# Rework of the kernel's tail: the last 256 tokens of the second feed-forward are computed token-major with a fused norm, and the output layout becomes a flat matrix

A Trainium2 kernel in Tile, reviewed for correctness before it was run.

## The reference

~~~python
import math
import jax, jax.numpy as jnp
from jax import lax
import numpy as np
D_MODEL = 1024
BATCH = 1
SEQ = 1024
DEPTH = 1
CHUNK = 64
N_META = 16
BLOCK = math.gcd(N_META, CHUNK)
N_MIXERS = 2
N_LAYERS_A = (DEPTH + N_MIXERS - 1) // N_MIXERS
N_LAYERS_B = DEPTH // N_MIXERS
EPS = 1e-6
D_FF = 2816
A_HEADS = 8
A_DK = D_MODEL // 2 // A_HEADS
A_DV = D_MODEL // A_HEADS
A_CONV = 4
A_QK = A_HEADS * A_DK
A_V = A_HEADS * A_DV
A_COLS = 2 * A_QK + 2 * A_V + 2 * A_HEADS
B_HEADS = 8
B_DK = 128
B_DV = D_MODEL // B_HEADS
B_F = B_HEADS * B_DK
B_I = B_HEADS * B_DV
B_COLS = 2 * B_F + 2 * B_I
kernel_name = 'hybrid_mlstm_hgrn2_macaron_trunk'
def rmsnorm(x, g):
    xf = x.astype(jnp.float32)
    y = xf * lax.rsqrt(jnp.mean(xf * xf, axis=-1, keepdims=True) + EPS)
    return (y * g.astype(jnp.float32)).astype(x.dtype)
def swiglu(x, w_in, w_out):
    gu = x @ w_in
    return (jax.nn.silu(gu[..., :D_FF]) * gu[..., D_FF:]) @ w_out
def causal_conv(x, w, b):
    kw, c = w.shape
    y = lax.conv_general_dilated(x, w[:, None, :].astype(x.dtype), window_strides=(1,),
                                 padding=[(kw - 1, 0)], dimension_numbers=('NWC', 'WIO', 'NWC'),
                                 feature_group_count=c)
    return y + b.astype(y.dtype)
def to_blocks(x):
    bsz, t = x.shape[0], x.shape[1]
    x = x.reshape((bsz, t // BLOCK, BLOCK) + x.shape[2:])
    return jnp.swapaxes(jnp.moveaxis(x, 1, 0), 2, 3)
def from_blocks(x):
    nb, bsz, h, l, d = x.shape
    x = jnp.moveaxis(jnp.swapaxes(x, 2, 3), 0, 1)
    return x.reshape(bsz, nb * l, h * d)
def mlstm_scan(q, k, v, ig, lf):
    _, bsz, nh, l, dk = q.shape
    dv = v.shape[-1]
    causal = jnp.tril(jnp.ones((l, l), dtype=bool))
    def step(carry, xs):
        c_prev, n_prev, m_prev = carry
        qb, kb, vb, ib, fb = xs
        bcum = jnp.cumsum(fb, axis=-1)
        dmat = jnp.where(causal, bcum[..., :, None] - bcum[..., None, :] + ib[..., None, :], -jnp.inf)
        g_inter = bcum + m_prev[..., None]
        m = jnp.maximum(g_inter, jnp.max(dmat, axis=-1))
        w_intra = jnp.exp(dmat - m[..., None])
        w_inter = jnp.exp(g_inter - m)
        s = jnp.einsum('bhld,bhsd->bhls', qb, kb) * w_intra
        num = jnp.einsum('bhls,bhsv->bhlv', s, vb) + w_inter[..., None] * jnp.einsum('bhvd,bhld->bhlv', c_prev, qb)
        den = jnp.sum(s, axis=-1) + w_inter * jnp.einsum('bhd,bhld->bhl', n_prev, qb)
        hb = num / jnp.maximum(jnp.abs(den), jnp.exp(-m))[..., None]
        b_last = bcum[..., -1]
        g_state = b_last[..., None] - bcum + ib
        m_new = jnp.maximum(b_last + m_prev, jnp.max(g_state, axis=-1))
        w_s = jnp.exp(g_state - m_new[..., None])
        decay = jnp.exp(b_last + m_prev - m_new)
        c_new = decay[..., None, None] * c_prev + jnp.einsum('bhsv,bhsd->bhvd', vb * w_s[..., None], kb)
        n_new = decay[..., None] * n_prev + jnp.einsum('bhs,bhsd->bhd', w_s, kb)
        return (c_new, n_new, m_new), hb
    init = (jnp.zeros((bsz, nh, dv, dk), jnp.float32), jnp.zeros((bsz, nh, dk), jnp.float32),
            jnp.zeros((bsz, nh), jnp.float32))
    _, hs = lax.scan(step, init, (q, k, v, ig, lf))
    return hs
def hgrn2_scan(q, k, v, lf):
    _, bsz, nh, l, dk = q.shape
    dv = v.shape[-1]
    causal = jnp.tril(jnp.ones((l, l), dtype=bool))
    def step(s_prev, xs):
        qb, kb, vb, fb = xs
        bcum = jnp.cumsum(fb, axis=-2)
        rel = jnp.where(causal[:, :, None], bcum[..., :, None, :] - bcum[..., None, :, :], -jnp.inf)
        a = jnp.sum(qb[..., :, None, :] * jnp.exp(rel) * kb[..., None, :, :], axis=-1)
        o = jnp.einsum('bhls,bhsv->bhlv', a, vb) + jnp.einsum('bhld,bhdv->bhlv', qb * jnp.exp(bcum), s_prev)
        b_last = bcum[..., -1, :]
        s_new = jnp.exp(b_last)[..., None] * s_prev + jnp.einsum(
            'bhsd,bhsv->bhdv', kb * jnp.exp(b_last[..., None, :] - bcum), vb)
        return s_new, o
    _, os_ = lax.scan(step, jnp.zeros((bsz, nh, dk, dv), jnp.float32), (q, k, v, lf))
    return os_
def mlstm_mixer(u, w_in, conv_w, conv_b, gate_b, w_out):
    bsz, t, _ = u.shape
    z = u @ w_in
    qk = jax.nn.silu(causal_conv(z[..., :2 * A_QK], conv_w, conv_b))
    v = z[..., 2 * A_QK:2 * A_QK + A_V]
    og = z[..., 2 * A_QK + A_V:2 * A_QK + 2 * A_V]
    gates = z[..., 2 * A_QK + 2 * A_V:].astype(jnp.float32) + gate_b.astype(jnp.float32)
    q = qk[..., :A_QK].reshape(bsz, t, A_HEADS, A_DK).astype(jnp.float32) * (A_DK ** -0.5)
    k = qk[..., A_QK:].reshape(bsz, t, A_HEADS, A_DK).astype(jnp.float32)
    v = v.reshape(bsz, t, A_HEADS, A_DV).astype(jnp.float32)
    ig = gates[..., :A_HEADS]
    lf = jax.nn.log_sigmoid(gates[..., A_HEADS:])
    hs = mlstm_scan(to_blocks(q), to_blocks(k), to_blocks(v), to_blocks(ig), to_blocks(lf))
    y = from_blocks(hs).astype(u.dtype) * jax.nn.sigmoid(og)
    return y @ w_out
def hgrn2_mixer(u, w_in, f_bias, lower_bound, g_norm, w_out):
    bsz, t, _ = u.shape
    z = u @ w_in
    q = jax.nn.silu(z[..., :B_F])
    fpre = z[..., B_F:2 * B_F].astype(jnp.float32) + f_bias.astype(jnp.float32)
    i_in = z[..., 2 * B_F:2 * B_F + B_I]
    g = z[..., 2 * B_F + B_I:]
    lf = jnp.logaddexp(jnp.log(lower_bound), jnp.log1p(-lower_bound) + jax.nn.log_sigmoid(fpre))
    k = (1.0 - lower_bound) * jax.nn.sigmoid(-fpre)
    q = q.reshape(bsz, t, B_HEADS, B_DK).astype(jnp.float32)
    k = k.reshape(bsz, t, B_HEADS, B_DK)
    lf = lf.reshape(bsz, t, B_HEADS, B_DK)
    v = i_in.reshape(bsz, t, B_HEADS, B_DV).astype(jnp.float32)
    o = hgrn2_scan(to_blocks(q), to_blocks(k), to_blocks(v), to_blocks(lf))
    y = from_blocks(o).astype(u.dtype) * jax.nn.sigmoid(g)
    return rmsnorm(y, g_norm) @ w_out
def setup_inputs(seed: int = 0) -> dict:
    key = jax.random.key(seed)
    ks = jax.random.split(key, 16)
    f32 = jnp.float32
    x = jax.random.normal(ks[0], (BATCH, SEQ, D_MODEL), f32)
    meta_tokens = jax.random.normal(ks[1], (N_META, D_MODEL), f32)
    norm_gains = 1.0 + 0.1 * jax.random.normal(ks[2], (DEPTH, 6, D_MODEL), f32)
    ffn_w_in = jax.random.normal(ks[3], (DEPTH, 2, D_MODEL, 2 * D_FF), f32) * D_MODEL ** -0.5
    ffn_w_out = jax.random.normal(ks[4], (DEPTH, 2, D_FF, D_MODEL), f32) * D_FF ** -0.5
    a_w_in = jax.random.normal(ks[5], (N_LAYERS_A, D_MODEL, A_COLS), f32) * D_MODEL ** -0.5
    a_conv_w = jax.random.normal(ks[6], (N_LAYERS_A, A_CONV, 2 * A_QK), f32) * A_CONV ** -0.5
    a_conv_b = 0.01 * jax.random.normal(ks[7], (N_LAYERS_A, 2 * A_QK), f32)
    i_bias = 0.1 * jax.random.normal(ks[8], (N_LAYERS_A, A_HEADS), f32)
    f_bias_a = jnp.linspace(3.0, 6.0, A_HEADS, dtype=f32)[None, :] + 0.1 * jax.random.normal(ks[9], (N_LAYERS_A, A_HEADS), f32)
    a_gate_b = jnp.concatenate([i_bias, f_bias_a], axis=-1)
    a_w_out = jax.random.normal(ks[10], (N_LAYERS_A, A_V, D_MODEL), f32) * A_V ** -0.5
    b_w_in = jax.random.normal(ks[11], (N_LAYERS_B, D_MODEL, B_COLS), f32) * D_MODEL ** -0.5
    b_f_bias = 0.1 * jax.random.normal(ks[12], (N_LAYERS_B, B_F), f32)
    b_lb_raw = 0.5 * jax.random.normal(ks[13], (DEPTH, B_F), f32)
    b_g_norm = 1.0 + 0.1 * jax.random.normal(ks[14], (N_LAYERS_B, B_I), f32)
    b_w_out = jax.random.normal(ks[15], (N_LAYERS_B, B_I, D_MODEL), f32) * B_I ** -0.5
    return {'x': x, 'meta_tokens': meta_tokens, 'norm_gains': norm_gains, 'ffn_w_in': ffn_w_in,
            'ffn_w_out': ffn_w_out, 'a_w_in': a_w_in, 'a_conv_w': a_conv_w, 'a_conv_b': a_conv_b,
            'a_gate_b': a_gate_b, 'a_w_out': a_w_out, 'b_w_in': b_w_in, 'b_f_bias': b_f_bias,
            'b_lb_raw': b_lb_raw, 'b_g_norm': b_g_norm, 'b_w_out': b_w_out}
def reference(x, meta_tokens, norm_gains, ffn_w_in, ffn_w_out, a_w_in, a_conv_w, a_conv_b, a_gate_b,
              a_w_out, b_w_in, b_f_bias, b_lb_raw, b_g_norm, b_w_out):
    bsz = x.shape[0]
    meta = jnp.broadcast_to(meta_tokens[None].astype(x.dtype), (bsz, N_META, D_MODEL))
    h = jnp.concatenate([meta, x], axis=1)
    sm = jax.nn.softmax(b_lb_raw.astype(jnp.float32), axis=0)
    lb_all = jnp.cumsum(sm, axis=0) - sm[0]
    for i in range(DEPTH):
        gn = norm_gains[i]
        h = h + 0.5 * rmsnorm(swiglu(rmsnorm(h, gn[0]), ffn_w_in[i, 0], ffn_w_out[i, 0]), gn[1])
        u = rmsnorm(h, gn[2])
        j = i // N_MIXERS
        if i % N_MIXERS == 0:
            y = mlstm_mixer(u, a_w_in[j], a_conv_w[j], a_conv_b[j], a_gate_b[j], a_w_out[j])
        else:
            y = hgrn2_mixer(u, b_w_in[j], b_f_bias[j], lb_all[i], b_g_norm[j], b_w_out[j])
        h = h + rmsnorm(y, gn[3])
        h = h + 0.5 * rmsnorm(swiglu(rmsnorm(h, gn[4]), ffn_w_in[i, 1], ffn_w_out[i, 1]), gn[5])
    return h[:, N_META:]
_drawn_inputs = setup_inputs
def setup_inputs(seed=0):
    import zlib
    import numpy as np
    out = dict(_drawn_inputs(seed))
    spreads = {}
    factors = {'a_conv_b': 3.946}
    for name, (base, spread) in spreads.items():
        noise = np.random.default_rng([zlib.crc32(name.encode()), seed]).standard_normal(out[name].shape)
        drawn = base * np.exp(spread * noise) if base else spread * noise
        out[name] = __import__('jax').numpy.asarray(drawn.astype(out[name].dtype))
    for name, factor in factors.items():
        out[name] = (out[name] * factor).astype(out[name].dtype)
    return out
~~~

## The kernel before

This version passed the check below.

Parts that the change does not touch are left out, as marked.

~~~python
from collections import deque
from contextlib import ExitStack
import numpy as np
import concourse.bass as bass
import concourse.tile as tile
from concourse import mybir
from concourse._compat import with_exitstack
F32 = mybir.dt.float32
F32R = mybir.dt.float32r
I32 = mybir.dt.int32
AF = mybir.ActivationFunctionType
ALU = mybir.AluOpType
PSUM = bass.MemoryType.PSUM
DRAM = bass.MemoryType.DRAM
P = 128
KT = 8
D = 1024
NF = 22
NMETA = 16
T = 1040
HEADS = 8
DK = 64
EPS = 1e-6
VW = 260
SL = 520
PASSES = ((0, 0), (0, 1), (1, 0))
class Half:
    def __init__(self, i, n, meta=0, s0=0):
        self.i, self.n, self.meta, self.s0 = i, n, meta, s0
        self.subs = [(0, n)] if n <= 512 else [(0, n // 2), (n // 2, n - n // 2)]
    def part(self, s0, n):
        return Half(self.i, n, 0, self.s0 + s0)
@with_exitstack
def trunk(ctx: ExitStack, tc: tile.TileContext, xa, xb, w1, w2, wqk, wv, wog, wo, par, cst, out):
    nc = tc.nc
    vec, act, pool, pe, sp = nc.vector, nc.scalar, nc.gpsimd, nc.tensor, nc.sync
    cp = ctx.enter_context(tc.tile_pool(name="cp", bufs=1))
    xp = ctx.enter_context(tc.tile_pool(name="xp", bufs=1))
    wr = ctx.enter_context(tc.tile_pool(name="wr", bufs=4))
    wc = ctx.enter_context(tc.tile_pool(name="wc", bufs=7))
    tp = ctx.enter_context(tc.tile_pool(name="tp", bufs=8))
    st = ctx.enter_context(tc.tile_pool(name="st", bufs=2))
    big = ctx.enter_context(tc.tile_pool(name="big", bufs=1, space=PSUM))
    small = ctx.enter_context(tc.tile_pool(name="small", bufs=4, space=PSUM))
    dram = ctx.enter_context(tc.tile_pool(name="dram", bufs=1, space=DRAM))
    def stage(name, bufs=1):
        es = ExitStack()
        return es, es.enter_context(tc.tile_pool(name=name, bufs=bufs, reuse_waits="tile"))
    A, B = Half(0, 528, NMETA), Half(1, 512, 0)
    C, E = Half(0, 512), Half(1, 512)
    def slot(i, name):
        return xp.tile([P, 8 * 528], F32R, name=name, tag=f"s{i}")
    def operand(i, name):
        return slot(i, name).rearrange("p (s k n) -> p s k n", s=2, k=4)
    def block(i, name):
        return slot(i, name).bitcast(F32).rearrange("p (k n) -> p k n", k=KT)
    R, xh = [None, None], [None, None]
    pk = cp.tile([P, 104], F32, name="pk")
    gains = pk[:, 0:48].rearrange("p (i k) -> p i k", k=KT)
    convw = pk[:, 48:80].rearrange("p (j k) -> p j k", k=KT)
    convb = pk[:, 80:88]
    ident = cp.tile([P, P], F32, name="ident")
    ones = cp.tile([P, 1], F32, name="ones")
    rn = [cp.tile([P, h.n], F32, name=f"rn{h.i}") for h in (A, B)]
    vec.memset(ones, 1.0)
    act.activation(cp.tile([P, 1], F32, name="table"), ones, AF.Silu)
    h1 = [dram.tile([P, KT, 512], F32, name=f"h1_{i}") for i in range(2)]
    h2 = [dram.tile([P, KT, 512], F32, name=f"h2_{i}") for i in range(2)]
    ad = [dram.tile([NF, P, 528], F32, name=f"a_{i}") for i in range(2)]
    hd = dram.tile([NF, 2, P, 528], F32, name="hd")
    xn = dram.tile([P, KT, 512], F32, name="xn")
    vd = dram.tile([9, P, D], F32, name="vd")
    ogd = dram.tile([8, P, KT, P], F32, name="ogd")
    def tmp(name):
        return tp.tile([P, 532], F32, name=name, tag="tmp")
    turn = [0]
    def bank(name, i=None):
        if i is None:
            i = turn[0]
        turn[0] = 1 - i
        return big.tile([P, 1024], F32, name=name, tag=f"b{i}")
    tasks = deque()
    def tick(n=1):
        for _ in range(n):
            while tasks:
                try:
                    next(tasks[0])
                    break
                except StopIteration:
                    tasks.popleft()
    def finish():
        while tasks:
            tick()
    def split_w(src, name):
        n = src.shape[-1]
        t = wc.tile([P, 2, SL], F32R, name=name, tag="w")
        act.copy(t[:, 0, :n], src)
        vec.tensor_tensor(t[:, 1, :n], src, t[:, 0, :n].bitcast(F32), ALU.subtract)
        return t
    def raw_w(src, name):
        t = wr.tile([P, 2 * SL], F32, name=f"{name}_raw", tag="raw")[:, : src.shape[-1]]
        sp.dma_start(t, src)
        return t
    class Plain:
# ... lines 105 to 111 left out
        def fetch(self):
            n = self.src.shape[-1]
            self.raw = wr.tile([P, 2 * SL], F32, name=f"{self.name}_raw", tag="raw")[:, :n]
# ... lines 115 to 118 left out
    class Pair:
        def __init__(self, li, f, sums):
            self.li, self.f, self.name, self.sums = li, f, f"w1j_{li}_{f}", sums
            self.made = {}
        def fetch(self):
            self.g, self.u = (raw_w(w1[self.li, self.f, :, j], f"{self.name}_{j}") for j in range(2))
        def part(self, q):
# ... lines 126 to 128 left out
            if q not in self.made:
# ... lines 130 to 135 left out
                t = self.made[q] = self.sums.tile([P, 512], F32, name=f"{self.name}_s{q}", tag=f"s{q}")
                vec.tensor_tensor(t, a, b, ALU.add if q == 5 else ALU.subtract)
            return self.made[q]
    REST = (6, 7, 5, 4, 3)
# ... lines 140 to 150 left out
    AHEAD = 5
    order, fetched, ready = deque(), deque(), deque()
    held, limit = [0, 0], [4]
    def fetch():
        while order and held[0] + order[0].raws <= limit[0]:
# ... lines 156 to 158 left out
            fetched.append(e)
    def next_w():
        while True:
            fetch()
# ... lines 163 to 171 left out
    SEGS = [range(14, 22), range(0, 8), range(8, 14)]
    TILES = [f for fs in SEGS for f in fs]
    def ffn_order(li, sums):
        for f in TILES:
            order.append(Plain(w1[li, f, :, 0], f"w1a_{li}_{f}", 2 if li == 0 and f == TILES[0] else 1))
        for f in TILES:
            pair = Pair(li, f, sums)
            order.extend(Product(pair, q) for q in REST)
    def down_order(li, b, fs, tag=""):
        c = slice(fs[0] * P, (fs[-1] + 1) * P)
        order.extend(Plain(w2[li, d, :, c], f"w2{tag}_{li}_{b.i}_{fs[0]}_{d}") for d in range(KT))
    def qkv_order(i):
        order.extend(Plain(wqk[c], f"wqk{i}_{c}") for c in (4, 5, 6, 7, 0, 1, 2, 3))
    def v_order(i, parts):
        order.extend(Plain(wv[g, j], f"wv{i}_{g}_{j}") for g in parts for j in range(2))
    def sq_order(w, nm):
# ... lines 188 to 194 left out
    def rstd(src, n, scale, name, ret, fast=False, r=None, lag=0, fine=False):
# ... lines 196 to 213 left out
        ps = small.tile([P, 512], F32, name=f"{name}_ms", tag="ps")
        for j, (_, _, w0) in enumerate(win):
            pe.matmul(ps[:, j : j + 1], lhsT=acc[:, w0 : w0 + 128], rhs=ones, start=True, stop=True)
        v = st.tile([P, 8], F32, name=f"{name}_v", tag="v")
        y = st.tile([P, 8], F32, name=f"{name}_y", tag="y")
        t = st.tile([P, 8], F32, name=f"{name}_t", tag="t")
# ... lines 220 to 223 left out
        for _ in range(3):
            vec.scalar_tensor_tensor(t, y, -0.5, y, ALU.mult, ALU.mult)
            vec.tensor_tensor(t, t, v, ALU.mult)
            vec.scalar_tensor_tensor(y, t, 1.5, y, ALU.add, ALU.mult)
        if scale != 1.0:
            vec.tensor_scalar(y, y, scale, None, ALU.mult)
        for _ in range(1 if fast else 3):
            yield
        if r is None:
            r = tmp(f"{name}_r")
        for j in range(0, nw, 4):
            pb = small.tile([P, 512], F32, name=f"{name}_rb{j}", tag="ps")
            part = win[j : j + 4]
            for jj, (t0, m, w0) in enumerate(part):
                pe.matmul(
                    pb[:, jj * 128 : jj * 128 + m],
                    lhsT=y[:, j + jj : j + jj + 1].to_broadcast([P, P]),
                    rhs=ident[:, t0 - w0 : t0 - w0 + m],
                    start=True,
                    stop=True,
                )
            a, b = part[0][0], part[-1][0] + part[-1][1]
            act.copy(r[:, a:b], pb[:, : b - a])
        ret.append(r)
        yield
    def split_to(dst_hi, dst_lo, src):
        act.copy(dst_hi, src)
        vec.tensor_tensor(dst_lo, src, dst_hi.bitcast(F32), ALU.subtract)
    def chain(b, gi, scale, res, spill, name, held=None):
        rs, n = R[b.i], b.n
        m = min(n, 512)
        ret = []
        fine = held is not None
        yield from rstd(lambda k: rs[:, k, :n], n, scale, name, ret)
        r = ret[0]
        h = {}
        def fetch_h(k):
            if fine and k < KT:
                h[k] = held[0][:, k]
            elif k < KT:
                h[k] = tmp(f"{name}_h{k}")
                pool.dma_start(h[k][:, :n], res[:, k, :n])
        fetch_h(0)
        fetch_h(1)
        yield
        def step(k):
            h0 = h.pop(k)
            y = rs[:, k, :n]
            vec.scalar_tensor_tensor(y, y, gains[:, gi, k : k + 1], r[:, :n], ALU.mult, ALU.mult)
            if fine:
                yield
            vec.tensor_tensor(y, y, h0[:, :n], ALU.add)
            if k % 2:
                pool.dma_start(spill[b.i][:, k - 1 : k + 1], rs[:, k - 1 : k + 1, n - m : n])
            fetch_h(k + 2)
            if fine:
                yield
            return y
        def whole(k):
            for _ in step(k):
                pass
            return rs[:, k, :n]
        yield from rstd(step if fine else whole, n, 1.0, f"{name}p", [], False, rn[b.i], 1, fine)
    def split_x(b, gi, dst, ks, name, keep=None):
        n, r = b.n, rn[b.i]
        for k in ks:
            t = tmp(f"{name}_x{k}")
            vec.scalar_tensor_tensor(t[:, :n], R[b.i][:, k, :n], gains[:, gi, k : k + 1], r[:, :n], ALU.mult, ALU.mult)
            if keep is not None:
                pool.dma_start(keep[:, k], t[:, :n])
            split_to(dst[:, 0, k % 4, :n], dst[:, 1, k % 4, :n], t[:, :n])
            yield
    def last_norm(b, gi, scale, res, name, fast, queue=None):
        rs, n, e = R[b.i], b.n, b.s0 + b.n
        ret = []
        yield from rstd(lambda k: rs[:, k, b.s0 : e], n, scale, name, ret, fast)
        r = ret[0]
        for k in range(KT):
            y = rs[:, k, b.s0 : e]
            if fast:
                act.activation(y, y, AF.Copy, scale=gains[:, gi, k : k + 1])
        for k in (0, 1, 2, 3, 4, 7, 5, 6) if fast else range(KT):
            y = rs[:, k, b.s0 : e]
            if fast:
                (pool if k == 7 else vec).tensor_tensor(y, y, r[:, :n], ALU.mult)
            else:
                vec.scalar_tensor_tensor(y, y, gains[:, gi, k : k + 1], r[:, :n], ALU.mult, ALU.mult)
            (pool if fast and k in (0, 2, 7) else vec).tensor_tensor(y, y, res(k), ALU.add)
            if not fast:
                queue.dma_start(out[b.i, :, k, b.s0 : e], y)
            elif k in (1, 3, 5, 6):
                j = k - k % 2
                (act if k % 4 == 1 else sp).dma_start(
                    out[b.i, :, j : j + 2, b.s0 : e], rs[:, j : j + 2, b.s0 : e])
            yield
    def shaped(t, n):
        return t[:, :n].rearrange("p (s c) -> p s c", s=2) if n > 512 else t[:, :n]
    def product(ps, w, x, m, first):
        for k in range(4):
            for pi, (wp_, xp_) in enumerate(PASSES):
                for s in range(2):
                    pe.matmul(
                        ps[:, s * 512 : s * 512 + m],
                        lhsT=w[:, wp_, k * P : (k + 1) * P],
                        rhs=x[:, xp_, k, s * m : (s + 1) * m],
                        start=(first and k == 0 and pi == 0),
                        stop=(k == 3 and pi == 2),
                        skip_group_check=True,
                    )
            if k % 2:
                tick()
    def pv(ps, n):
        return ps.rearrange("p (s c) -> p s c", s=2)[:, :, : n // 2]
    def tv(t, n):
        return t[:, :n].rearrange("p (s c) -> p s c", s=2)
    def heads(fs, X, n, scaled):
        for f in fs:
            w = next_w()
            t, c = tmp("ht"), tmp("hc")
            x = bank("hx")
            product(x, w[0], X[0], n // 2, True)
            act.copy(tv(t, n), pv(x, n))
            pool.dma_start(hd[f, 0, :, :n], t[:, :n])
            y = bank("hy")
            product(y, w[1], X[1], n // 2, True)
            vec.tensor_tensor(tv(c, n), tv(t, n), pv(y, n), ALU.add)
            if scaled:
                act.activation(c[:, :n], c[:, :n], AF.Silu)
            pool.dma_start(hd[f, 1, :, :n], c[:, :n])
    def joint(fs, X, b0, b1, r, then):
        n = b0.n
        m = n // 2
        kept = {}
        def fetch_head(f):
            u, g = tmp("u"), tmp("g")
            sp.dma_start(u[:, :n], hd[f, 0, :, :n])
            sp.dma_start(g[:, :n], hd[f, 1, :, :n])
            kept[f] = u, g
        p = 0
        fetch_head(fs[0])
        for i, f in enumerate(fs):
            v, c = tmp("v"), tmp("c")
            u, g = kept.pop(f)
            z = bank("pz", p)
            product(z, next_w()[0], X[4], m, True)
            if r is not None:
                vec.tensor_tensor(u[:, :n], u[:, :n], r[:, :n], ALU.mult)
                vec.tensor_tensor(g[:, :n], g[:, :n], r[:, :n], ALU.mult)
                act.activation(g[:, :n], g[:, :n], AF.Silu)
            vec.tensor_tensor(tv(u, n), tv(u, n), pv(z, n), ALU.add)
            then(f, 6)
            w = bank("pw", 1 - p)
            product(w, next_w()[0], X[5], m, True)
            vec.tensor_tensor(tv(v, n), tv(u, n), pv(w, n), ALU.add)
            then(f, 7)
            if i + 1 < len(fs):
                fetch_head(fs[i + 1])
            y = bank("py", p)
            product(y, next_w()[0], X[3], m, True)
            vec.tensor_tensor(tv(v, n), tv(v, n), pv(y, n), ALU.add)
            then(f, 5)
            product(w, next_w()[0], X[6], m, False)
            vec.tensor_tensor(tv(c, n), tv(u, n), pv(w, n), ALU.add)
            vec.tensor_tensor(g[:, :n], g[:, :n], c[:, :n], ALU.mult)
            pool.dma_start(ad[0][f, :, :n], g[:, :n])
            then(f, 4)
            product(y, next_w()[0], X[2], m, False)
            vec.tensor_tensor(tv(u, n), tv(u, n), pv(y, n), ALU.add)
            act.activation(u[:, :n], u[:, :n], AF.Silu)
# ... lines 393 to 396 left out
    def operands(src, b0, b1, gi, X, normed, bp, name):
# ... lines 398 to 401 left out
        def load(i, j):
            q = t[i, j] = bp.tile([P, 528], F32, name=f"{name}_{i}{j}", tag=f"x{i}{j // 4}",
                                  bufs=1 if (i, j // 4) == (0, 1) else 2)
            m = (b0, b1)[i].n
            pool.dma_start(q[:, :m], src[i][:, j, :m])
        for i, j in ((1, 0), (1, 4), (0, 0), (0, 4)):
            load(i, j)
        yield
        for k in range(4):
            for i, j in ((1, k), (1, k + 4), (0, k), (0, k + 4)):
                m = (b0, b1)[i].n
                q = t[i, j]
                if i or not normed:
                    vec.scalar_tensor_tensor(
                        q[:, :m], q[:, :m], gains[:, gi, j : j + 1], rn[i][:, :m], ALU.mult, ALU.mult)
                    yield
                if m < n:
# ... lines 419 to 426 left out
            t1 = bp.tile([P, 528], F32, name=f"{name}_t{k}", tag="t1")[:, :n]
# ... lines 428 to 444 left out
            yield
    alp = [None]
    def load_a(b, fs, dst):
        for i, f in enumerate(fs):
            t = alp[0].tile([P, 528], F32, name="al", tag="al")
            sp.dma_start(t[:, : b.n], ad[b.i][f, :, : b.n])
            split_to(dst[i // 4][:, 0, i % 4, : b.n], dst[i // 4][:, 1, i % 4, : b.n], t[:, : b.n])
            yield
    def down(b, fs, a, first, load=None, each=None):
        for d in range(KT):
            w = next_w()
            ps = bank("pd")
            for i in range(len(fs)):
                for pi, (wp_, xp_) in enumerate(PASSES):
                    for s, (s0, m) in enumerate(b.subs):
                        pe.matmul(
                            ps[:, s * 512 : s * 512 + m],
                            lhsT=w[i // 4][:, wp_, i % 4 * P : (i % 4 + 1) * P],
                            rhs=a[i // 4][:, xp_, i % 4, b.s0 + s0 : b.s0 + s0 + m],
                            start=(i == 0 and pi == 0),
                            stop=(i == len(fs) - 1 and pi == 2),
                        )
                if i % 2:
                    tick()
            dst = shaped(R[b.i][:, d, b.s0 : b.s0 + b.n], b.n)
            q = ps.rearrange("p (s c) -> p s c", s=2)[:, :, : b.n // 2] if b.n > 512 else ps[:, : b.n]
            if first:
                act.copy(dst, q)
            else:
                vec.tensor_tensor(dst, dst, q, ALU.add)
            for g in (load, each):
                if g is not None:
                    next(g, None)
    def downs(li, b0, b1, Z, a0, second):
        a1 = [operand(Z[4], f"a{li}_2"), operand(Z[5], f"a{li}_3")]
        R[0] = block(Z[2], f"r{li}_0")
        down(b0, SEGS[0], a0, True, load_a(b0, SEGS[1], a1))
        a2 = [operand(Z[3], f"a{li}_4"), operand(Z[6], f"a{li}_5")]
        c0 = [operand(Z[0], f"a{li}_6"), operand(Z[1], f"a{li}_7")]
        tasks.append(load_a(b1, SEGS[0], c0))
        down(b0, SEGS[1], a1, False, load_a(b0, SEGS[2], a2))
        c1 = [operand(Z[4], f"a{li}_8"), operand(Z[5], f"a{li}_9")]
        finish()
        yield
        down(b0, SEGS[2], a2, False, load_a(b1, SEGS[1], c1), second[0])
        tasks.append(second[0])
        R[1] = block(Z[3], f"r{li}_1")
        down(b1, SEGS[0], c0, True)
        yield
        c2 = [operand(Z[6], f"a{li}_10"), operand(Z[0], f"a{li}_11")]
        down(b1, SEGS[1], c1, False, load_a(b1, SEGS[2], c2))
        yield c2
    es, sums = stage("s0")
    es_b, bp = stage("b0")
    ffn_order(0, sums)
    for b in (A, B):
        for fs in SEGS:
            down_order(0, b, fs)
    v_order(0, range(4)), qkv_order(0), sq_order(wog, "wog0")
    qkv_order(1), v_order(1, (1, 2, 0, 3)), sq_order(wog, "wog1"), sq_order(wo, "wo0"), sq_order(wo, "wo1")
    sp.dma_start(pk, par)
    Z = list(range(7))
    R[0] = block(Z[5], "xa")
    sp.dma_start(R[0][:, 0:2], xa[:, 0:2])
    limit[0] = 1
    fetch()
    for k in (2, 4, 6):
        sp.dma_start(R[0][:, k : k + 2], xa[:, k : k + 2])
    limit[0] = 4
    fetch()
    sp.dma_start(ident, cst[:, 0:128])
    X = [None] * 7
    X[0], X[1] = operand(Z[0], "x0_0"), operand(Z[1], "x0_1")
    for k in range(KT):
        x, g, o = R[0][:, k], gains[:, 0, k : k + 1], X[k // 4]
        act.activation(o[:, 0, k % 4], x, AF.Copy, scale=g)
        vec.scalar_tensor_tensor(o[:, 1, k % 4], x, g, o[:, 0, k % 4].bitcast(F32), ALU.mult, ALU.subtract)
    R[1] = block(Z[6], "xb")
    for k in range(0, KT, 2):
        sp.dma_start(R[1][:, k : k + 2, :512], xb[:, k : k + 2])
    def operands0():
        yield from rstd(lambda k: R[0][:, k], A.n, 1.0, "n00", [], True, rn[0])
        yield from rstd(lambda k: R[1][:, k, :512], B.n, 1.0, "n01", [], True, rn[1])
        for i in range(2, 7):
            X[i] = operand(Z[i], f"x0_{i}")
        yield from operands((xa, xb), A, B, 0, X, False, bp, "o0")
    tasks.append(operands0())
    heads(TILES, X, A.n, False)
    finish()
    def first_a(li, b, Z):
        a0 = []
        def then(f, q):
            if f == 0 and q == 6:
                a0.extend((operand(Z[0], f"a{li}_0"), operand(Z[1], f"a{li}_1")))
                tasks.append(load_a(b, SEGS[0], a0))
        return a0, then
    es_b.close()
    es_al, alp[0] = stage("al0", 2)
    a0, then = first_a(0, A, Z)
    joint(TILES, X, A, B, rn[0], then)
    finish()
    es_al.close()
    es.close()
    es_al, alp[0] = stage("al1", 4)
    ca0 = chain(A, 1, 0.5, xa, h1, "ca0")
    ca1 = chain(B, 1, 0.5, xb, h1, "ca1")
    phase = downs(0, A, B, Z, a0, (ca0, ca1))
    next(phase)
    next(phase)
    xh[0] = [operand(Z[1], "xh0_0"), None]
    tasks.append(split_x(A, 2, xh[0][0], range(4), "ca0"))
    c2 = next(phase)
    xh[0][1] = operand(Z[4], "xh0_1")
    tasks.append(split_x(A, 2, xh[0][1], range(4, 8), "ca0"))
    down(B, SEGS[2], c2, False, None, ca1)
    finish()
    es_al.close()
    xh[1] = [operand(Z[5], "xh1_0"), operand(Z[6], "xh1_1")]
    tasks.append(ca1)
    tasks.append(split_x(B, 2, xh[1][0], range(4), "ca1"))
    tasks.append(split_x(B, 2, xh[1][1], range(4, 8), "ca1"))
    limit[0] = 3
    es_mc, mc = stage("mc")
    es_mp, mp = stage("mp", 2)
    if True:
        mask = mc.tile([P, P], F32, name="mask")
        sp.dma_start(mask, cst[:, 128:256])
        keep = slot(Z[0], "keep")
        kf = keep.bitcast(F32)
        state = kf[:, 0:520].rearrange("p (j v) -> p j v", v=130)
        AE = kf[:, 520:1050]
        mext = AE[64:72]
        va = [kf[:, o : o + 1040].rearrange("p (h v) -> p h v", v=130) for o in (1050, 2090)]
        qs = kf[:, 3130:3642].rearrange("p (j t) -> p j t", j=4)
        pool.memset(AE, 0.0)
        for v in va:
            pool.memset(v[:, :, 128:130], 1.0)
        nmd = dram.tile([8, HEADS, P], F32, name="nmd")
        wid = dram.tile([8, HEADS, P], F32, name="wid")
        halo = mc.tile([P, KT, 4], F32, name="halo")
        mlast = mc.tile([8, 1], F32, name="mlast")
        pool.memset(mlast, 0.0)
        nmm = mc.tile([8, HEADS], F32, name="nmm")
        pool.memset(halo, 0.0)
        def fm(h, name, every=2):
            w = next_w()
            ps = bank(f"{name}_ps")
            for k in range(KT):
                for pi, (wp_, xp_) in enumerate(PASSES):
                    for s, (s0, m) in enumerate(h.subs):
                        pe.matmul(
                            ps[:, s * 512 : s * 512 + m],
                            lhsT=w[k // 4][:, wp_, k % 4 * P : (k % 4 + 1) * P],
                            rhs=xh[h.i][k // 4][:, xp_, k % 4, s0 : s0 + m],
                            start=(k == 0 and pi == 0),
                            stop=(k == KT - 1 and pi == 2),
                        )
                if k % every == every - 1:
                    tick()
            return ps
        def psv(h, ps, p0=0, p1=P):
# ... lines 606 to 608 left out
        def sbv(h, t):
            return t.rearrange("p (s c) -> p s c", s=2) if h.n > 512 else t
        def gates(h, gt, ps_of):
            n, nc_ = h.n, len(ps_of)
            g3 = gt[:, : 40 * nc_].rearrange("p (c g) -> p c g", g=40)
            fg = g3[:, :, 32:40]
            w = tmp("gw")
            def part(j):
                return w[:, 40 * j : 40 * j + 8 * nc_].rearrange("p (c g) -> p c g", g=8)
            u, s, z = part(0), part(1), part(2)
            for c0, q in ((0, g3[:, :, 0:8]), (8, fg)):
                vec.tensor_tensor(q, q, pk[:, 88 + c0 : 96 + c0].unsqueeze(1).to_broadcast([P, nc_, 8]), ALU.add)
            vec.scalar_tensor_tensor(u, fg, -1.0, fg, ALU.mult, ALU.max)
            act.activation(u, u, AF.Exp, scale=-1.0)
            vec.tensor_scalar(s, u, 2.0, None, ALU.add)
            vec.reciprocal(s, s)
            vec.tensor_tensor(s, s, u, ALU.mult)
            vec.tensor_tensor(z, s, s, ALU.mult)
            vec.tensor_scalar(u, z, 1.0 / 17, None, ALU.mult)
            for c in (15, 13, 11, 9, 7, 5, 3):
                vec.scalar_tensor_tensor(u, u, 1.0 / c, z, ALU.add, ALU.mult)
# ... lines 630 to 636 left out
            for j, (t0, L) in enumerate(ps_of):
                ps = small.tile([P, 512], F32, name="pgt", tag="ps")
# ... lines 639 to 680 left out
        def values(h, parts):
            toks = ([(0, 0, NMETA)] if h.meta else []) + [
                (1 + 4 * h.i + c, h.meta + c * P, P) for c in range(4)]
            for g in parts:
# ... lines 685 to 687 left out
                for ci, t0, L in toks:
                    ps = small.tile([P, 512], F32, name="pv", tag="ps")
# ... lines 690 to 724 left out
        def scan_loads(h, c):
# ... lines 726 to 728 left out
            W = mp.tile([P, HEADS, P], F32, name="W", tag="W")
            wb = mp.tile([P, 4, P], F32, name="wb", tag="wb")
# ... lines 731 to 735 left out
        def scan_chunk(h, c):
            meta = c < 0
            L = NMETA if meta else P
# ... lines 739 to 746 left out
            ps = small.tile([P, 512], F32, name="pat", tag="ps")
            pe.transpose(ps[:L, 0:P], AE[:, t0 : t0 + L], ident)
            at = mp.tile([P, 40], F32, name="at", tag="at")
            vec.tensor_copy(at[:L], ps[:L, 0:40])
            ps = small.tile([P, 512], F32, name="pkt", tag="ps")
            for j in range(4):
                pe.transpose(ps[:L, j * P : (j + 1) * P], qk[:, 4 + j, t0 : t0 + L], ident)
            kw = mp.tile([P, HEADS, DK], F32, name="kw", tag="kw", bufs=1)
# ... lines 755 to 757 left out
            if meta:
                scan_loads(h, 0)
                pd = small.tile([P, 512], F32, name="pdm", tag="ps")
                pe.matmul(pd[:L, 0:HEADS], lhsT=ones[:8].to_broadcast([8, L]), rhs=nmm, start=True, stop=True)
                wm = mp.tile([P, HEADS], F32, name="wm", tag="wm")
# ... lines 763 to 766 left out
            else:
# ... lines 768 to 772 left out
                pss = [small.tile([P, 512], F32, name=f"pss{e}", tag="ps") for e in range(2)]
# ... lines 774 to 783 left out
                yt = mp.tile([P, HEADS, P], F32, name="yt", tag="yt", bufs=1)
                dn = mp.tile([P, 24], F32, name="dn", tag="dn")
                for g in range(2):
                    pn = [small.tile([P, 512], F32, name=f"pn{e}", tag="ps") for e in range(2)]
# ... lines 788 to 811 left out
            for j0 in (0, 3):
                pu = small.tile([P, 512], F32, name="pu_", tag="ps")
                js = range(j0, min(j0 + 3, 4))
                for j in js:
                    for e in range(2):
                        pe.matmul(pu[e * DK : (e + 1) * DK, (j - j0) * 129 : (j - j0 + 1) * 129],
                                  lhsT=kw[:L, 2 * j + e], rhs=v[:L, 2 * j + e, 0:129], start=True, stop=True)
                for j in js:
                    src, dst = pu[:, (j - j0) * 129 : (j - j0 + 1) * 129], state[:, j, 0:129]
                    if meta:
                        vec.tensor_copy(dst, src)
                    else:
                        vec.scalar_tensor_tensor(dst, dst, wb[:, j, P - 1 : P], src, ALU.mult, ALU.add)
            if c in (0, 1, 2):
                scan_loads(h, c + 1)
# ... lines 827 to 829 left out
            og = wr.tile([P, KT, P], F32, name="og", tag="raw")
            sp.dma_start(og, ogd[4 * h.i + c])
            for g in range(2):
                py = small.tile([P, 512], F32, name="py", tag="ps")
                for hh in range(4):
                    pe.transpose(py[:, hh * P : (hh + 1) * P], yt[:, 4 * g + hh], ident)
                t = tmp("yo")
                tv = t[:, :512].rearrange("p (j t) -> p j t", j=4)
                vec.tensor_tensor(tv, py.rearrange("p (j t) -> p j t", j=4), og[:, 4 * g : 4 * g + 4], ALU.mult)
                o = xh[h.i][g][:, :, :, c * P : (c + 1) * P]
                split_to(o[:, 0], o[:, 1], tv)
                yield
        def mixer_out(h, ticks, each):
            for d in range(KT):
                w = next_w()
                ps = bank("po")
                for k in range(KT):
                    for pi, (wp_, xp_) in enumerate(PASSES):
                        pe.matmul(ps[:, :512], lhsT=w[k // 4][:, wp_, k % 4 * P : (k % 4 + 1) * P],
                                  rhs=xh[h.i][k // 4][:, xp_, k % 4, 0:512],
                                  start=(k == 0 and pi == 0), stop=(k == KT - 1 and pi == 2))
                    if k in ticks:
                        tick()
                act.copy(R[h.i][:, d, :512], ps[:, :512])
                next(each)
        values(A, range(4))
        keys_queries(A)
        out_gates(A)
        finish()
        for c in range(-1, 4):
            tasks.append(scan_chunk(A, c))
        keys_queries(B)
        values(B, (1, 2))
# ... lines 863 to 867 left out
        for c in range(4):
            tasks.append(scan_chunk(B, c))
        rb = []
        cm0 = chain(C, 3, 1.0, h1[0], h2, "cm0")
        cm1 = chain(E, 3, 1.0, h1[1], h2, "cm1", rb)
        mixer_out(A, (0, 1, 3, 4, 6, 7), cm0)
        finish()
    es_mp.close()
    es_mc.close()
    rb.append(block(Z[0], "rb"))
    for k in range(0, KT, 2):
        pool.dma_start(rb[0][:, k : k + 2, :512], h1[1][:, k : k + 2])
    es, sums = stage("s1")
    es_b, bp = stage("b1")
    limit[0] = 4
    ffn_order(1, sums)
    for b in (C, E):
        for fs in SEGS:
            down_order(1, b, fs)
    down_order(1, E, SEGS[2], "x")
    X = [None] * 7
    Z = [Z[i] for i in (1, 4, 5, 6, 0, 2, 3)]
    X[0], X[1] = operand(Z[0], "x1_0"), operand(Z[1], "x1_1")
    tasks.append(cm0)
    tasks.append(split_x(C, 4, X[0], range(4), "cm0", xn))
    tasks.append(split_x(C, 4, X[1], range(4, 8), "cm0", xn))
    mixer_out(B, (0, 1, 2, 3, 5, 6, 7), cm1)
    finish()
    def operands1():
        yield from cm1
        for i in range(2, 7):
            X[i] = operand(Z[i], f"x1_{i}")
        yield from operands((xn, h2[1]), C, E, 4, X, True, bp, "o1")
    tasks.append(operands1())
    heads(TILES, X, 512, True)
    finish()
    es_b.close()
    es_al, alp[0] = stage("al2", 2)
    a0, then = first_a(1, C, Z)
    joint(TILES, X, C, E, None, then)
    finish()
    es_al.close()
    es.close()
    es_al, alp[0] = stage("al3", 4)
    def resid(k):
        t = tmp(f"cb0_h{k}")
        sp.dma_start(t[:, :512], h2[0][:, k])
        return t[:, :512]
    phase = downs(1, C, E, Z, a0, (last_norm(C, 5, 0.5, resid, "cb0", False, pool), None))
    next(phase)
    next(phase)
    res = block(Z[1], "res")
    for k in range(0, KT, 2):
        pool.dma_start(res[:, k : k + 2, :512], h2[1][:, k : k + 2])
    c2 = next(phase)
    finish()
    E0, E1 = E.part(0, 256), E.part(256, 256)
    ends = [last_norm(q, 5, 0.5, lambda k, q=q: res[:, k, q.s0 : q.s0 + 256], f"cb1{q.s0}", q is E1, sp)
            for q in (E0, E1)]
    down(E0, SEGS[2], c2, False, None, ends[0])
    tasks.append(ends[0])
    down(E1, SEGS[2], c2, False, None, ends[1])
    finish()
    for _ in ends[1]:
        pass
    es_al.close()
def _layout(inputs):
    f = {k: np.asarray(inputs[k]) for k in inputs}
    x = np.concatenate([f["meta_tokens"], f["x"][0]], 0)
    xt = x.reshape(T, KT, P).transpose(2, 1, 0)
    def tiles(w):
        c = w.shape[1] // P
        return w.reshape(KT, P, c, P).transpose(2, 1, 0, 3).reshape(c, P, KT * P)
    w1 = f["ffn_w_in"][0].reshape(2, KT, P, 2, NF, P).transpose(0, 4, 2, 3, 1, 5).reshape(2, NF, P, 2, D)
    w2 = f["ffn_w_out"][0].reshape(2, NF, P, KT, P).transpose(0, 3, 2, 1, 4).reshape(2, KT, P, NF * P)
    wa = f["a_w_in"][0]
    wv = np.concatenate([wa[:, 3072:3088], wa[:, 1024:2048]], 1)
    wv = wv.reshape(2, 4, P, 4, VW).transpose(3, 0, 2, 1, 4).reshape(4, 2, P, 4 * VW)
    par = np.zeros((P, 104), np.float32)
    par[:, 0:48] = f["norm_gains"][0].reshape(6, KT, P).transpose(2, 0, 1).reshape(P, 48)
    par[:, 48:80] = f["a_conv_w"][0].reshape(4, KT, P).transpose(2, 0, 1).reshape(P, 32)
    par[:, 80:88] = f["a_conv_b"][0].reshape(KT, P).T
    par[:, 88:104] = f["a_gate_b"][0]
    cst = np.zeros((P, 256 + 1056), np.float32)
    cst[:, 0:128] = np.eye(P)
    cst[:, 128:256] = np.where(np.arange(P)[:, None] <= np.arange(P)[None, :], 0.0, -1e30)
    cst[0:8, 256:] = 1.0
    cst[0:8, [256] + [256 + 16 + 128 * c for c in range(4)]] = 0.0
    cst[0:8, [256 + 528 + 128 * c for c in range(4)]] = 0.0
    return {
        "xa": xt[:, :, :528], "xb": xt[:, :, 528:], "w1": w1, "w2": w2, "wqk": tiles(wa[:, 0:1024]), "wv": wv,
        "wog": tiles(wa[:, 2048:3072]), "wo": tiles(f["a_w_out"][0]), "par": par, "cst": cst,
    }
def kernel(**inputs):
    import concourse.bacc as bacc
    from concourse.bass_utils import run_bass_kernel_spmd
    arrays = {k: np.ascontiguousarray(v) for k, v in _layout(inputs).items()}
    nc = bacc.Bacc("TRN2", target_bir_lowering=False, num_devices=1)
    args = [nc.dram_tensor(k, a.shape, mybir.dt.from_np(a.dtype), kind="ExternalInput").ap() for k, a in arrays.items()]
    args.append(nc.dram_tensor("out", (2, P, KT, 512), F32, kind="ExternalOutput").ap())
    with tile.TileContext(nc) as tc:
        trunk(tc, *args)
    r = run_bass_kernel_spmd(nc, [arrays], core_ids=[0])
    o = np.asarray(r.results[0]["out"])
    return np.ascontiguousarray(o.transpose(0, 3, 2, 1).reshape(1, 1024, D))
~~~

## The change

The last 256 tokens of the second FFN's down projection are computed with tokens on the output partitions and model columns on the free dimension. The final RMSNorm then becomes a per-partition sum taken straight from PSUM, and the output rows go out in natural layout. The residual for those tokens is transposed on the tensor engine ahead of time, and the last three weight tiles are kept so that the four accumulators finish one after another. The first 768 tokens keep the feature-major path, with a simpler `last_norm` spread over more scheduling steps.

~~~diff
--- before.py
+++ after.py
@@ -30,9 +30,9 @@
         self.subs = [(0, n)] if n <= 512 else [(0, n // 2), (n // 2, n - n // 2)]
     def part(self, s0, n):
         return Half(self.i, n, 0, self.s0 + s0)
 @with_exitstack
-def trunk(ctx: ExitStack, tc: tile.TileContext, xa, xb, w1, w2, wqk, wv, wog, wo, par, cst, out):
+def trunk(ctx: ExitStack, tc: tile.TileContext, xa, xb, w1, w2, w2t, g5, wqk, wv, wog, wo, par, cst, out):
     nc = tc.nc
     vec, act, pool, pe, sp = nc.vector, nc.scalar, nc.gpsimd, nc.tensor, nc.sync
     cp = ctx.enter_context(tc.tile_pool(name="cp", bufs=1))
     xp = ctx.enter_context(tc.tile_pool(name="xp", bufs=1))
@@ -292,31 +292,25 @@
             if keep is not None:
                 pool.dma_start(keep[:, k], t[:, :n])
             split_to(dst[:, 0, k % 4, :n], dst[:, 1, k % 4, :n], t[:, :n])
             yield
-    def last_norm(b, gi, scale, res, name, fast, queue=None):
-        rs, n, e = R[b.i], b.n, b.s0 + b.n
+    def last_norm(b, gi, scale, res, name, dst, pause=0):
+        rs, n = R[b.i], b.n
         ret = []
-        yield from rstd(lambda k: rs[:, k, b.s0 : e], n, scale, name, ret, fast)
+        yield from rstd(lambda k: rs[:, k, :n], n, scale, name, ret)
         r = ret[0]
+        h = res(0)
         for k in range(KT):
-            y = rs[:, k, b.s0 : e]
-            if fast:
-                act.activation(y, y, AF.Copy, scale=gains[:, gi, k : k + 1])
-        for k in (0, 1, 2, 3, 4, 7, 5, 6) if fast else range(KT):
-            y = rs[:, k, b.s0 : e]
-            if fast:
-                (pool if k == 7 else vec).tensor_tensor(y, y, r[:, :n], ALU.mult)
-            else:
-                vec.scalar_tensor_tensor(y, y, gains[:, gi, k : k + 1], r[:, :n], ALU.mult, ALU.mult)
-            (pool if fast and k in (0, 2, 7) else vec).tensor_tensor(y, y, res(k), ALU.add)
-            if not fast:
-                queue.dma_start(out[b.i, :, k, b.s0 : e], y)
-            elif k in (1, 3, 5, 6):
-                j = k - k % 2
-                (act if k % 4 == 1 else sp).dma_start(
-                    out[b.i, :, j : j + 2, b.s0 : e], rs[:, j : j + 2, b.s0 : e])
-            yield
+            y, h0 = rs[:, k, :n], h
+            vec.scalar_tensor_tensor(y, y, gains[:, gi, k : k + 1], r[:, :n], ALU.mult, ALU.mult)
+            if k + 1 < KT:
+                h = res(k + 1)
+            for _ in range(1 + pause):
+                yield
+            vec.tensor_tensor(y, y, h0, ALU.add)
+            pool.dma_start(dst[:, k], y)
+            for _ in range(1 + pause):
+                yield
     def shaped(t, n):
         return t[:, :n].rearrange("p (s c) -> p s c", s=2) if n > 512 else t[:, :n]
     def product(ps, w, x, m, first):
         for k in range(4):
@@ -474,9 +468,10 @@
                 vec.tensor_tensor(dst, dst, q, ALU.add)
             for g in (load, each):
                 if g is not None:
                     next(g, None)
-    def downs(li, b0, b1, Z, a0, second):
+    def downs(li, b0, b1, Z, a0, second, part=None, rest=None):
+        e = part or b1
         a1 = [operand(Z[4], f"a{li}_2"), operand(Z[5], f"a{li}_3")]
         R[0] = block(Z[2], f"r{li}_0")
         down(b0, SEGS[0], a0, True, load_a(b0, SEGS[1], a1))
         a2 = [operand(Z[3], f"a{li}_4"), operand(Z[6], f"a{li}_5")]
@@ -488,13 +483,13 @@
         yield
         down(b0, SEGS[2], a2, False, load_a(b1, SEGS[1], c1), second[0])
         tasks.append(second[0])
         R[1] = block(Z[3], f"r{li}_1")
-        down(b1, SEGS[0], c0, True)
+        down(e, SEGS[0], c0, True)
         yield
-        c2 = [operand(Z[6], f"a{li}_10"), operand(Z[0], f"a{li}_11")]
-        down(b1, SEGS[1], c1, False, load_a(b1, SEGS[2], c2))
-        yield c2
+        c2 = [operand(Z[6], f"a{li}_10"), operand(Z[0], f"a{li}_11") if part is None else rest]
+        down(e, SEGS[1], c1, False, load_a(b1, SEGS[2], c2))
+        yield c0, c1, c2
     es, sums = stage("s0")
     es_b, bp = stage("b0")
     ffn_order(0, sums)
     for b in (A, B):
@@ -552,9 +547,9 @@
     next(phase)
     next(phase)
     xh[0] = [operand(Z[1], "xh0_0"), None]
     tasks.append(split_x(A, 2, xh[0][0], range(4), "ca0"))
-    c2 = next(phase)
+    c2 = next(phase)[2]
     xh[0][1] = operand(Z[4], "xh0_1")
     tasks.append(split_x(A, 2, xh[0][1], range(4, 8), "ca0"))
     down(B, SEGS[2], c2, False, None, ca1)
     finish()
@@ -883,9 +878,9 @@
     ffn_order(1, sums)
     for b in (C, E):
         for fs in SEGS:
             down_order(1, b, fs)
-    down_order(1, E, SEGS[2], "x")
+    order.extend(Plain(w2t[f], f"w2t_{f}") for fs in SEGS for f in fs)
     X = [None] * 7
     Z = [Z[i] for i in (1, 4, 5, 6, 0, 2, 3)]
     X[0], X[1] = operand(Z[0], "x1_0"), operand(Z[1], "x1_1")
     tasks.append(cm0)
@@ -908,29 +903,110 @@
     finish()
     es_al.close()
     es.close()
     es_al, alp[0] = stage("al3", 4)
+    es_z, zp = stage("z")
+    E0 = E.part(0, 256)
+    outs = (
+        out[0:512].rearrange("(p a) (b t) -> p (a b) t", a=4, b=2),
+        out[512:768].rearrange("(p a) (b t) -> p (a b) t", a=2, b=4),
+        out[768:1024].rearrange("(c t) d -> c t d", c=2),
+    )
+    gr = zp.tile([P, D], F32, name="gr")
+    pool.dma_start(gr, g5.to_broadcast([P, D]))
+    act.activation(gr, gr, AF.Copy, scale=0.5)
     def resid(k):
         t = tmp(f"cb0_h{k}")
         sp.dma_start(t[:, :512], h2[0][:, k])
         return t[:, :512]
-    phase = downs(1, C, E, Z, a0, (last_norm(C, 5, 0.5, resid, "cb0", False, pool), None))
+    cx = zp.tile([P, 2, 2, 528], F32R, name="cx")
+    def residual_t(resT):
+        q = {}
+        for j in range(5):
+            if j < 4:
+                q[j] = tmp(f"rt{j}")
+                pool.dma_start(q[j][:, :512].rearrange("p (k t) -> p k t", k=2), h2[1][:, 2 * j : 2 * j + 2, 256:512])
+                yield
+            if j:
+                t = q[j - 1]
+                ps = small.tile([P, 512], F32, name="prt", tag="ps")
+                for kk in range(2):
+                    for c in range(2):
+                        pe.transpose(ps[:, (2 * c + kk) * P : (2 * c + kk + 1) * P],
+                                     t[:, kk * 256 + c * P : kk * 256 + (c + 1) * P], ident)
+                act.copy(resT[:, :, (j - 1) * 256 : j * 256], ps.rearrange("p (c d) -> p c d", c=2))
+                yield
+    phase = downs(1, C, E, Z, a0, (last_norm(C, 5, 0.5, resid, "cb0", outs[0], 2), None), E0, cx)
     next(phase)
     next(phase)
-    res = block(Z[1], "res")
+    res = R[1][:, :, 264:520]
     for k in range(0, KT, 2):
-        pool.dma_start(res[:, k : k + 2, :512], h2[1][:, k : k + 2])
-    c2 = next(phase)
+        pool.dma_start(res[:, k : k + 2], h2[1][:, k : k + 2, 0:256])
+    c = next(phase)
     finish()
-    E0, E1 = E.part(0, 256), E.part(256, 256)
-    ends = [last_norm(q, 5, 0.5, lambda k, q=q: res[:, k, q.s0 : q.s0 + 256], f"cb1{q.s0}", q is E1, sp)
-            for q in (E0, E1)]
-    down(E0, SEGS[2], c2, False, None, ends[0])
-    tasks.append(ends[0])
-    down(E1, SEGS[2], c2, False, None, ends[1])
+    resT = slot(Z[2], "resT").bitcast(F32)[:, : 2 * D].rearrange("p (c d) -> p c d", c=2)
+    tasks.append(residual_t(resT))
+    end0 = last_norm(E0, 5, 0.5, lambda k: res[:, k], "cb1", outs[1])
+    down(E0, SEGS[2], c[2], False, None, end0)
+    tasks.append(end0)
+    pt = [bank("pt0"), [small.tile([P, 512], F32, name=f"pt1{h}", tag="ps") for h in range(2)]]
+    pt = [[pt[0][:, 0:512], pt[0][:, 512:1024]], pt[1]]
+    ss = st.tile([P, 8], F32, name="ss", tag="ss")
+    small_ = st.tile([P, 16], F32, name="ends", tag="ends")
+    def step(i, w, t, h, ticks):
+        for pi, (wp_, xp_) in enumerate(PASSES):
+            g, j = (i // 8, i % 8) if i < 16 else (2, i - 16)
+            pe.matmul(
+                pt[t][h],
+                lhsT=c[g][j // 4][:, xp_, j % 4, 256 + t * P : 256 + (t + 1) * P],
+                rhs=w[h][:, wp_, :512],
+                start=(i == 0 and pi == 0),
+                stop=(i == NF - 1 and pi == 2),
+            )
+        if ticks:
+            tick()
+    KEEP = 3
+    for i in range(NF - KEEP):
+        w = next_w()
+        for t in range(2):
+            for h in range(2):
+                step(i, w, t, h, h)
+    ws = [next_w() for _ in range(KEEP)]
     finish()
-    for _ in ends[1]:
-        pass
+    act.activation(small_[:, 15:16], resT[:, 0, 0:1], AF.Sqrt, bias=1.0, scale=0.0)
+    ready_y = {}
+    def half_done(t, h):
+        p = pt[t][h]
+        q = tmp(f"zq{t}{h}")
+        act.activation(q[:, :512], p, AF.Square, accum_out=ss[:, 2 * t + h : 2 * t + h + 1])
+        y = ready_y[t, h] = tmp(f"zy{t}{h}")
+        vec.tensor_tensor(y[:, :512], p, gr[:, h * 512 : (h + 1) * 512], ALU.mult)
+        if h == 0:
+            vec.tensor_scalar(ss[:, 4 + t : 5 + t], ss[:, 2 * t : 2 * t + 1], 1.0 / D, EPS, ALU.mult, ALU.add)
+    def tile_done(t):
+        b, m, v, r, q = ss[:, 4 + t : 5 + t], ss[:, 2 * t + 1 : 2 * t + 2], *(
+            small_[:, 4 * t + i : 4 * t + i + 1] for i in range(3))
+        act.activation(q, m, AF.Sqrt, bias=b, scale=1.0 / D)
+        vec.scalar_tensor_tensor(v, m, 1.0 / D, b, ALU.mult, ALU.add)
+        vec.reciprocal(r, q)
+        vec.scalar_tensor_tensor(q, r, -0.5, r, ALU.mult, ALU.mult)
+        vec.tensor_tensor(q, q, v, ALU.mult)
+        vec.scalar_tensor_tensor(r, q, 1.5, r, ALU.add, ALU.mult)
+        for h in range(2):
+            y, o = ready_y[t, h][:, :512], slice(h * 512, (h + 1) * 512)
+            vec.scalar_tensor_tensor(y, y, r, resT[:, t, o], ALU.mult, ALU.add)
+            (act if t and h else sp).dma_start(outs[2][t, :, o], y)
+    for t in range(2):
+        for h in range(2):
+            for i, w in enumerate(ws):
+                step(NF - KEEP + i, w, t, h, False)
+            if t:
+                half_done(t, h)
+        if not t:
+            half_done(t, 0)
+            half_done(t, 1)
+        tile_done(t)
+    es_z.close()
     es_al.close()
 def _layout(inputs):
     f = {k: np.asarray(inputs[k]) for k in inputs}
     x = np.concatenate([f["meta_tokens"], f["x"][0]], 0)
@@ -954,19 +1030,24 @@
     cst[0:8, 256:] = 1.0
     cst[0:8, [256] + [256 + 16 + 128 * c for c in range(4)]] = 0.0
     cst[0:8, [256 + 528 + 128 * c for c in range(4)]] = 0.0
     return {
-        "xa": xt[:, :, :528], "xb": xt[:, :, 528:], "w1": w1, "w2": w2, "wqk": tiles(wa[:, 0:1024]), "wv": wv,
+        "xa": xt[:, :, :528], "xb": xt[:, :, 528:], "w1": w1, "w2": w2,
+        "w2t": f["ffn_w_out"][0, 1].reshape(NF, P, D), "g5": f["norm_gains"][0, 5:6], "wqk": tiles(wa[:, 0:1024]), "wv": wv,
         "wog": tiles(wa[:, 2048:3072]), "wo": tiles(f["a_w_out"][0]), "par": par, "cst": cst,
     }
 def kernel(**inputs):
     import concourse.bacc as bacc
     from concourse.bass_utils import run_bass_kernel_spmd
     arrays = {k: np.ascontiguousarray(v) for k, v in _layout(inputs).items()}
     nc = bacc.Bacc("TRN2", target_bir_lowering=False, num_devices=1)
     args = [nc.dram_tensor(k, a.shape, mybir.dt.from_np(a.dtype), kind="ExternalInput").ap() for k, a in arrays.items()]
-    args.append(nc.dram_tensor("out", (2, P, KT, 512), F32, kind="ExternalOutput").ap())
+    args.append(nc.dram_tensor("out", (D, D), F32, kind="ExternalOutput").ap())
     with tile.TileContext(nc) as tc:
         trunk(tc, *args)
     r = run_bass_kernel_spmd(nc, [arrays], core_ids=[0])
     o = np.asarray(r.results[0]["out"])
-    return np.ascontiguousarray(o.transpose(0, 3, 2, 1).reshape(1, 1024, D))
+    parts, t0 = [], 0
+    for n in (512, 256):
+        parts.append(o[t0 : t0 + n].reshape(P, KT, n).transpose(2, 1, 0).reshape(n, D))
+        t0 += n
+    return np.ascontiguousarray(np.concatenate([*parts, o[t0:]], 0)[None])
~~~

## The check

The check is the build for the chip, then a run in the instruction-level simulator with its race detector on. The run must end, and the outputs must be finite and agree with the reference within bounds. The ways it can end:

A. it passes
B. a data race: two accesses to the same memory (SBUF, PSUM or DRAM) that nothing orders, a PSUM bank conflict among them
C. a semaphore race: a wait that different increments can meet, or an increment or clear that is not ordered with a wait and can change what the wait sees
D. deadlock or hang: instructions wait on each other for ever, whether the build finds the cycle, the simulator stops, or the run times out
E. NaN or inf turns up in an output or on the way
F. wrong values: finite, but they differ from the reference by more than the check allows
G. a read of memory that was never written or still holds another tile's data, or an access out of bounds
H. the build refuses the kernel: no space, an operand or instruction that the hardware rules do not allow, or a check of the builder such as low-precision accumulation
I. the chip stops the program with an error

## The review, before the run

**Weight order.** `order` now supplies 24 `w2` tiles for C, 24 for E, then 22 of `w2t`. The code consumes `down` for C three times, for E0 three times, then 19 + `KEEP` = 22. The `w2t` order (14–21, 0–7, 8–13) matches `c[0]`, `c[1]`, `c[2]` under `(i // 8, i % 8) if i < 16 else (2, i - 16)`. A 1024-wide `Plain` gives two 512-wide tiles, as `heads` already relies on.

**Slots of `xp`.** During the last loop c0 holds Z[0] and Z[1], c1 holds Z[4] and Z[5], and c2 holds Z[6] plus `cx`. `R[1]` holds Z[3] and `resT` holds Z[2]. All seven are distinct. `operand(Z[0]) if part is None else rest` keeps c0 alive. `resT` replaces `R[0]` only after `finish()` has traced all of cb0, so Tile makes its first write wait for those output DMAs. `res` sits in `R[1]` at columns 264:520, clear of 0:256 and inside 528.

**`wc` slots.** Seven buffers; the kept weights hold six. Splitting tile 21 needs slots of tiles 17 and 18, whose matmuls come earlier in the code, so no cycle forms.

**PSUM.** `pt0` is one two-bank tile; `pt10` and `pt11` take two of the four small slots. Each accumulator owns a bank, so one `start` cannot clear another's bits. `start` falls only at i = 0, pi = 0, and `stop` at i = 21, pi = 2. `residual_t` yields 8 times, against 24 ticks in `down(E0, SEGS[2])`, so it is finished. `end0` still needs small tiles and has two slots, each short-lived.

**Bank sharing.** In `half_done`, ScalarE squares `p` while VectorE multiplies the same `p` by `gr`. The Trainium skill's PSUM page counts even two reads of one bank and quadrant as a collision. Tile serializes a same-bank pair of two engines within a tensor, so an order exists. In the code the two halves of `pt0` are read only after both groups stop.

**`tmp` slots.** The tail makes four `zq` and four `zy` against eight buffers. Each `zq` is dead after its activation, and `finish()` has retired `end0`. During cb0 the live set after `rstd` is `r` and two residual tiles.

**Layouts.** `outs[0]` has offset p·4096 + k·512 + t, and `outs[1]` has p·2048 + k·256 + t. Both `(a b)` merges are contiguous, and the host reshapes invert them. `outs[2]` is already token-major. `residual_t` puts block kk, chunk c at `(2 * c + kk) * P`; the copy lands at column (2(j−1)+kk)·128 + p, which is the model index. Argument order matches the `_layout` dictionary.

**Numerics.** `ss[4 + t]` is the first half's sum/D + EPS; the second half enters through `scale=1.0 / D` and again in `v`. The Newton step is r(1.5 − 0.5·v·r²). `gr` carries the factor 0.5, and the residual is added once. The products keep all three split passes, with weight and activation indices correctly swapped between operands.

**Uninitialised reads.** c0, c1 and c2 are loaded for all 512 columns by `load_a(b1, ...)`, and six `next` calls cover c2. Columns 256:512 are therefore written. `ss` and `small_` are read only at written columns. The table warm-up reads `resT` after it is filled.

**Space.** Persistent pools take about 187 KB per partition. `al3` adds 8448 bytes, `gr` 4096 and `cx` 8448: about 208,000 of the about 212,800 usable bytes. `es_z` closes before `es_al`, in stack order.

**First FFN.** `next(phase)[2]` takes the same c2 as before, and `part=None` leaves that path unchanged.

**Least trusted.** The ScalarE and VectorE reads of the same accumulator bank deserve the least trust. After them come builder forms that the shown code had not used: `g5.to_broadcast` on a DRAM source, the float `bias=1.0`, and the merged `(a b)` output view. Each looks legal.

Chances: A 87%, B 3%, C 1%, D 2%, E 1%, F 2%, G 1%, H 3%, I 0%.

Forecast: A.

## The result

The version passed the check. It also gave the right result on a Trainium2 chip.

## Why

The version passed the simulator check, and the result on a Trainium2 chip was right. No run of a variant is shown, so every slip named below is not run.

**Slots that must outlive the down passes.** The last loop contracts over `c0`, `c1` and `c2` together, so all of them must still hold the activations. Previously the second tile of `c2` took Z[0], which is `c0`'s slot. The line `operand(Z[0], f"a{li}_11") if part is None else rest` sends it to `cx` instead.

Z[0], Z[1], Z[4], Z[5] and Z[6] then hold activations, Z[3] holds `R[1]` and Z[2] holds `resT`. Taking Z[0] for `c2` would have set a new tile's writer against `c0` readers that come later in the code.

**The size of `cx`.** `SEGS[2]` has six tiles, so the second part of `c2` uses only j = 4 and 5, which are indices 0 and 1. `cx` is therefore 2·2·528·4 = 8448 bytes per partition, half of an `operand`. By the review's sum the pools reach about 208,000 of about 212,800 bytes. A full operand would add another 8448 and pass the limit.

**`res` and `resT`.** `res = R[1][:, :, 264:520]` stands after the second `next(phase)`, and `R[1] = block(Z[3], ...)` runs inside that step. E0 accumulates in columns 0:256, so the residual and the sum do not overlap. Placed one `next` earlier, `res` would have named the old block.

`resT` reuses `R[0]`'s slot, but `finish()` first traces all of `cb0`. Tile therefore sees the last readers of `R[0]`, the output DMAs included, before the first write of `resT`.

**Kept weights.** `KEEP = 3` holds six half tiles against `bufs=7` in `wc`. With slots reused in turn, the halves of tile 21 follow those of tiles 17 (second) and 18 (first). The matmuls of both tiles come earlier in the code.

With `KEEP = 4` the second half of tile 21 would wait for tile 18's first half. The last matmul of that half comes later in the code, behind matmuls that need tile 21's second half. If the scheduler keeps that order, it is a cycle.

**PSUM.** The four accumulators have four separate banks: two in `pt0` and two small tiles. `start=(i == 0 and pi == 0)` clears each bank once, although the four groups are open at the same time. With two open groups in one bank, the later `start` would have cleared the earlier group's bits.

For t = 0 the code places the reads of both halves after the last matmuls of both groups. For t = 1 the two halves are separate tiles, so one can be read while the other is still being written. Tile orders the ScalarE and VectorE reads of one bank.

**Numbers.** The product keeps all three passes, with `xp_` on `lhsT` and `wp_` on `rhs`. Using `wp_` for both would have counted the main product twice and lost the two cross terms. For the last 256 tokens the branch factor 0.5 sits in `gr` alone, and EPS enters once, in `ss[4 + t]`.

The Trainium skill's ScalarE page gives the square-root table a loose accuracy budget. The Newton step that follows refines `r` against `v`, so the result does not rest on the table alone.

**Layout.** `outs[0]` has offset 4096p + 512k + t and `outs[1]` has 2048p + 256k + t. These are exactly the host's `reshape(P, KT, n)`. The transposed residual lands at column 128k + p, which matches the weight columns.

**What is not settled.** The prefetch code in `next_w` is partly left out, so its margin is known only from the pass. The error against the reference is not shown. Nothing isolates which of these guards was needed.

## On a chip

A simulator pass leaves open how engine timing and table accuracy turn out on silicon: the Trainium skill's PSUM page says that two engines in one bank and quadrant at the same time raise an error and can return wrong data, and the ScalarE and VectorE reads of `p` are kept apart only by Tile's waits. Here the chip result was also right, which covers the chip runs made and says nothing of other inputs.

## The review in hindsight

The forecast was right. The step that bears most on it is the slot table: "All seven are distinct", together with the remark that `rest` "keeps c0 alive". The change makes the old activations live longer, and that is where a cycle could have come from. The `wc` count against the kept weights and the bank-per-accumulator argument closed the next two risks.

One real gap is small. For `g5.to_broadcast`, `bias=1.0` and the merged output view, the review says "Each looks legal". The output view was worked out with offsets, but for the other two the review cited no line of the code and no page. The run settled them; the reading had not.

## What to carry to other kernels

When a change makes a late loop read buffers that earlier code recycled, list every slot with its last reader in code order, and check that no new tile takes one of those slots first. When tiles of one tag are kept across a loop, count them against that tag's `bufs`, and look at the tile that needs the last slot. When several accumulation groups that each begin with a `start` are open at once in the same quadrants, give each its own PSUM bank, because a `start` clears the written-bits of the whole bank over the quadrants it writes. When an output layout changes, work out the flat offset on both the device side and the host side.
